# A change to a kernel

A Trainium2 kernel in raw Bass. Each change is traced through the code before it is run; then its result is given, and at the end why.

## The inputs

From the reference program:

~~~python
D_MODEL = 1024
BATCH = 1
SEQ = 256
DEPTH = 2
D_MIX = D_MODEL
POOL_WIDTH = D_MIX // 4
POOL_WINDOWS = (2, 4, 8, 16)
POOL_GROUP = POOL_WIDTH // len(POOL_WINDOWS)
QK_NOPE = 128
QK_ROPE = 64
V_HEAD = 128
ATTN_WIDTH = D_MIX - POOL_WIDTH
N_HEADS = ATTN_WIDTH // V_HEAD
Q_LORA = 384
KV_LORA = 256
IN_WIDTH = POOL_WIDTH + Q_LORA + KV_LORA + QK_ROPE
ROPE_THETA = 10000.0
Q_BLOCK = 128
N_EXPERTS = 64
TOP_K = 8
N_GROUPS = 8
TOPK_GROUPS = 4
D_EXPERT = D_MODEL // 4
ROUTED_SCALE = 2.5
DISPATCH_BLOCK = 256
DEEPNORM_ALPHA = (2.0 * DEPTH) ** 0.25
DEEPNORM_BETA = (8.0 * DEPTH) ** -0.25
LN_EPS = 1e-5
RMS_EPS = 1e-6
kernel_name = "hybrid_pool_mla_moe_deepnorm_adaln"
_drawn_inputs = setup_inputs
def setup_inputs(seed: int = 0) -> dict:
    key = jax.random.key(seed)
    ks = jax.random.split(key, 26)
    L, D, E, F = DEPTH, D_MODEL, N_EXPERTS, D_EXPERT
    def nrm(k, shape, scale):
        return jax.random.normal(k, shape, jnp.float32) * scale
    return {
        "x": nrm(ks[0], (BATCH, SEQ, D), 1.0),
        "c": nrm(ks[1], (BATCH, D), 1.0),
        "positions": (jnp.arange(SEQ, dtype=jnp.int32)[None, :]
                      + jax.random.randint(ks[2], (BATCH, 1), 0, 4096, dtype=jnp.int32)),
        "w_ada": nrm(ks[3], (L, D, 6 * D), D ** -0.5),
        "b_ada": nrm(ks[4], (L, 6 * D), 0.01),
        "w_in": nrm(ks[5], (L, D, IN_WIDTH), D ** -0.5),
        "q_norm_g": 1.0 + nrm(ks[6], (L, Q_LORA), 0.01),
        "kv_norm_g": 1.0 + nrm(ks[7], (L, KV_LORA), 0.01),
        "w_uq": nrm(ks[8], (L, Q_LORA, N_HEADS * (QK_NOPE + QK_ROPE)), Q_LORA ** -0.5),
        "w_ukv": nrm(ks[9], (L, KV_LORA, N_HEADS * (QK_NOPE + V_HEAD)), KV_LORA ** -0.5),
        "w_pool": nrm(ks[10], (L, len(POOL_WINDOWS), POOL_GROUP, POOL_GROUP), POOL_GROUP ** -0.5),
        "pool_scale": 1.0 + nrm(ks[11], (L, POOL_WIDTH), 0.1),
        "w_out": nrm(ks[12], (L, D_MIX, D), DEEPNORM_BETA * D_MIX ** -0.5),
        "ln1_g": 1.0 + nrm(ks[13], (L, D), 0.01),
        "ln1_b": nrm(ks[14], (L, D), 0.01),
        "w_router": nrm(ks[15], (L, D, E), D ** -0.5),
        "router_bias": nrm(ks[16], (L, E), 0.01),
        "w_exp_gate": nrm(ks[17], (L, E, D, F), D ** -0.5),
        "w_exp_up": nrm(ks[18], (L, E, D, F), D ** -0.5),
        "w_exp_down": nrm(ks[19], (L, E, F, D), DEEPNORM_BETA * F ** -0.5),
        "w_sh_gate": nrm(ks[20], (L, D, F), D ** -0.5),
        "w_sh_up": nrm(ks[21], (L, D, F), D ** -0.5),
        "w_sh_down": nrm(ks[22], (L, F, D), DEEPNORM_BETA * F ** -0.5),
        "ln2_g": 1.0 + nrm(ks[23], (L, D), 0.01),
        "ln2_b": nrm(ks[24], (L, D), 0.01),
    }
def setup_inputs(seed=0):
    import zlib
    import numpy as np
    out = dict(_drawn_inputs(seed))
    spreads = {}
    factors = {'q_norm_g': 7.072, 'kv_norm_g': 4.11}
    for name, (base, spread) in spreads.items():
        noise = np.random.default_rng([zlib.crc32(name.encode()), seed]).standard_normal(out[name].shape)
        drawn = base * np.exp(spread * noise) if base else spread * noise
        out[name] = __import__('jax').numpy.asarray(drawn.astype(out[name].dtype))
    for name, factor in factors.items():
        out[name] = (out[name] * factor).astype(out[name].dtype)
    return out
~~~

## The kernel

This version passes the check below. Parts that the changes do not touch are left out, as marked.

~~~python
from contextlib import ExitStack
import numpy as np
import concourse.bass as bass
from concourse import mybir
P = 128
F32 = mybir.dt.float32
F32R = mybir.dt.float32r
I32 = mybir.dt.int32
ALU = mybir.AluOpType
ACT = mybir.ActivationFunctionType
AX_X = mybir.AxisListType.X
NT = 2
T = NT * P
D = 1024
KT = D // P
L = 2
WINDOWS = (2, 4, 8, 16)
POOL = 256
QL, KVL, ROPE, NOPE, VH = 384, 256, 64, 128, 128
HALF = ROPE // 2
H = 6
INW = POOL + QL + KVL + ROPE
HW = INW // 2
QW = NOPE + ROPE
E, NG, TOPG, TOPK = 64, 8, 4, 8
F = 256
FT = F // P
UNIT = 64
RING = 4
ALPHA = (2.0 * L) ** 0.25
LN_EPS, RMS_EPS = 1e-5, 1e-6
ROUTED = 2.5
SCALE = float(QW) ** -0.5
NEG = -1e30
ADA_W = 2048
ADA_PARTS = 6 * D // ADA_W
ADA_BUFS = 4
ADA_USES = ADA_PARTS * KT // ADA_BUFS
TWO_PI_PARTS = (6.28125, 0.0019350051879882812, 3.0199159819567396e-07)
MAGIC = 12582912.0
SLOT_W = 3 * KT * F
DVE_LINKS = 83
B0 = 1
MAXB = B0 + L * (E // 2) * (T // UNIT)
C_ID = 0
C_GATE = C_ID + P
C_MASK = C_GATE + NT * 2
C_UP = C_MASK + 3 * P
C_ONE = C_UP + P
C_IOTA = C_ONE + P
C_FREQ = C_IOTA + UNIT
C_LT = C_FREQ + HALF
C_KEY = C_LT + NG * NG
C_KEYC = C_KEY + E
C_NUM = C_KEYC + 1
C_N = C_NUM + 1
def shape_constants():
# ... lines 58 to 80 left out
    second = band[:, P:, P:].transpose(1, 0, 2).reshape(P, -1)
    return c, np.ascontiguousarray(np.concatenate([first, second], axis=1).astype(np.float32))
def decoder_trunk(nc, x, c, positions, w_ada, b_ada, w_in, q_norm_g, kv_norm_g, w_uq, w_ukv, w_pool,
                  pool_scale, w_out, ln1_g, ln1_b, w_router, router_bias, w_exp_gate, w_exp_up,
                  w_exp_down, w_sh_gate, w_sh_up, w_sh_down, ln2_g, ln2_b, consts_dram, band_dram, out):
    mod_dram = nc.dram_tensor("mod_rows", (L, 6 * D), F32, kind="Internal").ap()
    ds = bass.ds
    with ExitStack() as ctx:
        ctx.enter_context(nc.allow_non_contiguous_dma(reason="short vectors laid on partitions"))
        def sb(name, cols, dt=F32, rows=P):
            return ctx.enter_context(nc.sbuf_tensor(name, [rows, cols], dt))
        def sem(name):
            return ctx.enter_context(nc.semaphore(name))
        ring = sb("ring", RING * SLOT_W)
        w1 = sb("w1", KT * D)
        w2 = sb("w2", 4560)
        scat = ctx.enter_context(nc.sbuf_tensor("scat", [P, T + 2 * D], F32R))
# ... lines 98 to 106 left out
        colv = sb("colv", 8)
        btab = sb("btab", E // 2 + 1, I32, 1)
        otab = sb("otab", E, I32, 1)
        x3 = x_sb[:, :].rearrange("p (j d) -> p j d", j=NT)
# ... lines 111 to 123 left out
        def gate_w(s):
            return ring[:, s * SLOT_W:s * SLOT_W + KT * F].rearrange("p (k f) -> p k f", k=KT)
        def up_w(s):
            return ring[:, s * SLOT_W + KT * F:s * SLOT_W + 2 * KT * F].rearrange("p (k f) -> p k f", k=KT)
        def down_w(s):
            return ring[:, s * SLOT_W + 2 * KT * F:(s + 1) * SLOT_W].rearrange("p (k d) -> p k d", k=FT)
        def gate_up(s):
            return ring[:, s * SLOT_W:s * SLOT_W + 2 * KT * F].rearrange("p (q k f) -> p q k f", q=2, k=KT)
        ada = [ring[:, s * ADA_W:(s + 1) * ADA_W].rearrange("p (g n) -> p g n", g=4) for s in range(ADA_BUFS)]
        c32v = c32[:, :].rearrange("p (k n) -> p k n", k=KT)
# ... lines 134 to 136 left out
        def carve(n):
            at[0] += n
            return ring[:, at[0] - n:at[0]]
        proj3 = carve(NT * INW).rearrange("p (j n) -> p j n", j=NT)
        qT3 = carve(H * T).rearrange("p (h t) -> p h t", h=H)
# ... lines 142 to 158 left out
        PT = temp[:, 768:1536].rearrange("p (b n) -> p b n", b=2)
        junk = temp[:, 1536:1536 + QL]
        mt = [0]
        def moe(n):
            mt[0] += n
            return w2[:, mt[0] - n:mt[0]]
        h2p = moe(NT * D).rearrange("p (j d) -> p j d", j=NT)
        hTb = moe(KT * P).rearrange("p (k n) -> p k n", k=KT)
        ST = scat[:, 0:T]
        y_hi, y_lo = scat[:, T:T + D], scat[:, T + D:]
        S = moe(NT * P).rearrange("p (j g n) -> p j g n", j=NT, g=2)
# ... lines 170 to 172 left out
        R = moe(NT * E).rearrange("p (j e) -> p j e", j=NT)
        G = moe(NT * E).rearrange("p (j e) -> p j e", j=NT)
        Rc = moe(NT * 2).rearrange("p (j g) -> p j g", j=NT)
        Gc = const[:, C_GATE:C_GATE + NT * 2].rearrange("p (j g) -> p j g", j=NT)
        TW = P + NT * 2
# ... lines 178 to 184 left out
        def rt(i, n=NT * E):
            return temp[:, i:i + n]
        score = rt(0).rearrange("p (j e) -> p j e", j=NT)
        choice = rt(128).rearrange("p (j e) -> p j e", j=NT)
# ... lines 189 to 216 left out
        mx = small[:, 60:72].rearrange("p (h s) -> p h s", h=H)
        nmx = small[:, 72:84].rearrange("p (h s) -> p h s", h=H)
        sm = small[:, 84:96].rearrange("p (h s) -> p h s", h=H)
        rsm = small[:, 96:108].rearrange("p (h s) -> p h s", h=H)
        ubase = small[0:1, 108:109]
        cs = sb("cs", NT * ROPE)
        cosv = cs[:, 0:NT * HALF].rearrange("p (j r) -> p j r", j=NT)
        sinv = cs[:, NT * HALF:].rearrange("p (j r) -> p j r", j=NT)
        c8 = temp[0:KT, 0:P]
        ang = temp[:, 512:512 + NT * HALF].rearrange("p (j r) -> p j r", j=NT)
        turns = temp[:, 576:576 + NT * HALF].rearrange("p (j r) -> p j r", j=NT)
        red = temp[:, 640:640 + NT * HALF].rearrange("p (j r) -> p j r", j=NT)
        ps = ctx.enter_context(nc.psum_tensor("ps", [P, 8, 512], F32))
        acc3 = ps[:, 0:4, :].rearrange("p (j h) n -> p j h n", j=NT)
        B_F, B_T, B_0, B_1 = 4, 5, 6, 7
        names = """consts_in x_in c_in pos_in eps_set cT_done c32_ready bias_in ada_done mod_val_ready
        modT_done modl_ready mod_written
        rope_ready layer_ready xT_done xT_ready win_in proj_done projA_ready projD_ready ssq_ready std_ready
        lat_ready krp_ready band_in tm_done tm_ready lat_done latT_ready krT_done krT_ready vec_in wpool_in pool_done
        pool_ready w2_in jobs_done jobsA_ready jobsD_ready qr_ready qrT_done qrT_ready scores_done s_ready
        exp_ready probs_ready pT_done PT_ready pv_done pv_ready wout_in mix_done rows1_in rows2_in ln_stats
        ln_std ln_coef ln_norm h2_ready h2T_done h2T_ready router_in rbias_in logits_done esc_ready sh_up_done
        shsil_ready shmid_ready sel_ready rank_done table_ready rg_ready
        sh_landed S_ready gath_done hT_ready gu_done sil_ready mid_ready midT_done midT_ready down_done
        ST_done ST_ready y0_ready y1_ready scat_done sh_free out_done ang_ready hi_ready y_free count_ready key_ready place_ready order_done gc_ready rc_ready pro_link
        dve_link waits_passed dist_ready""".split()
        s = {n: sem(n) for n in names}
        ada_landed = [sem(f"ada_landed{i}") for i in range(ADA_BUFS)]
        ada_used = [sem(f"ada_used{i}") for i in range(ADA_BUFS)]
        w_landed = [sem(f"w_landed{i}") for i in range(RING)]
        w_free = [sem(f"w_free{i}") for i in range(RING)]
        def passed(eng):
            eng.sem_inc(s["waits_passed"], 1)
        def blocks(eng, r):
            begin = eng.value_load(btab[0:1, ds(r, 1)], min_val=B0, max_val=MAXB)
            return begin, eng.value_load(btab[0:1, ds(r + 1, 1)], min_val=B0, max_val=MAXB)
        def placed(eng, place):
            return eng.value_load(otab[0:1, ds(place, 1)], min_val=0, max_val=E - 1)
        block = ctx.enter_context(nc.Block())
        def start_counts(eng, counts="", twice="", ones=()):
            for n in counts.split():
                eng.sem_inc(s[n], B0)
            for n in twice.split():
                eng.sem_inc(s[n], 2 * B0)
            for one in ones:
                eng.sem_inc(one, 1)
        @block.sync
        def _(sp):
            sp.dma_start(c8, c.rearrange("b (k p) -> (b k) p", p=P)).then_inc(s["c_in"], 16)
            sp.dma_start(const[:, :], consts_dram).then_inc(s["consts_in"], 16)
            sp.dma_start(posi, positions.rearrange("b (j p) -> p (b j)", p=P)).then_inc(s["pos_in"], 16)
            sp.dma_start(x3, x.rearrange("b (j p) d -> p (b j) d", p=P)).then_inc(s["x_in"], 16)
            def ada_tiles(l, first, end):
                for t in range(first, end):
                    part, kt = divmod(t, KT)
                    sp.wait_ge(ada_used[t % ADA_BUFS], l * ADA_USES + t // ADA_BUFS + 1)
                    src = w_ada[ds(l, 1), kt * P:(kt + 1) * P, part * ADA_W:(part + 1) * ADA_W]
                    sp.dma_start(ada[t % ADA_BUFS], src.rearrange("a p (g n) -> p (a g) n", g=4)).then_inc(ada_landed[t % ADA_BUFS], 16)
            def ada_bias(l, part):
                src = b_ada[ds(l, 1), part * ADA_W:(part + 1) * ADA_W]
                for g in range(4):
                    sp.dma_start(mod_bias[part][32 * g:32 * g + 32, :],
                                 src[:, g * 512:(g + 1) * 512].to_broadcast([32, 512])).then_inc(s["bias_in"], 16)
            def store_mod(l, part):
                sp.wait_ge(s["mod_val_ready"], l * 3 + part + 1)
                dst = mod_dram[ds(l, 1), part * ADA_W:(part + 1) * ADA_W].rearrange("a (g n) -> (a g) n", g=4)
                sp.dma_start(dst, mod_val[part][0:P:32, :]).then_inc(s["mod_written"], 16)
                sp.wait_ge(s["mod_written"], (l * 2 + part) * 16)
            def lay(w, l):
                return w[ds(l, 1)]
            def expert(slot, l, e):
                sp.dma_start(gate_w(slot), w_exp_gate[ds(l, 1), ds(e, 1)].rearrange("a b (p k) f -> p (a b k) f", k=KT)).then_inc(w_landed[slot], 16)
                sp.dma_start(up_w(slot), w_exp_up[ds(l, 1), ds(e, 1)].rearrange("a b (p k) f -> p (a b k) f", k=KT)).then_inc(w_landed[slot], 16)
                sp.dma_start(down_w(slot), w_exp_down[ds(l, 1), ds(e, 1)].rearrange("a b (k p) d -> p (a b k) d", p=P)).then_inc(w_landed[slot], 16)
            def row(dst, src, sm_):
                sp.dma_start(dst, src.to_broadcast([P, D])).then_inc(sm_, 16)
            with sp.Fori(0, L) as l:
                def mod_row(dst, m, sm_):
                    row(dst, mod_dram[ds(l, 1), m * D:(m + 1) * D], sm_)
                sp.wait_ge(s["sh_free"], l + 1)
                ada_bias(l, 0)
# ... lines 298 to 311 left out
                for g in range(2):
                    sp.dma_start(wpool3[:, g, :], w_pool[ds(l, 1), 2 * g:2 * g + 2].rearrange("a g c d -> (a g c) d")).then_inc(s["wpool_in"], 16)
                sp.dma_start(uq3, lay(w_uq, l).rearrange("a (k p) n -> p (a k) n", p=P)).then_inc(s["w2_in"], 16)
                sp.dma_start(ukv3, lay(w_ukv, l).rearrange("a (k p) n -> p (a k) n", p=P)).then_inc(s["w2_in"], 16)
# ... lines 316 to 343 left out
                sp.wait_ge(s["table_ready"], l + 1)
                passed(sp)
                with sp.Fori(1, E // RING) as i:
                    for k in range(RING):
# ... lines 348 to 354 left out
        def _(pe):
            mm = nc.tensor.matmul
            tr = nc.tensor.transpose
            start_counts(pe, "gu_done midT_done ST_done scat_done", "gath_done down_done",
                         [s["mix_done"], s["sh_free"], *ada_used])
            pe.wait_ge(s["consts_in"], 16)
# ... lines 361 to 363 left out
            def modulation(l, part):
                for kt in range(KT):
                    t = part * KT + kt
                    pe.wait_ge(ada_landed[t % ADA_BUFS], (l * ADA_USES + t // ADA_BUFS + 1) * 16)
                    passed(pe)
                    for g in range(4):
                        last = mm(ps[32 * g:32 * g + 32, 7, :], c32v[:, kt, :], ada[t % ADA_BUFS][:, g, :],
                                  start=kt == 0, stop=kt == KT - 1)
                    last.then_inc(ada_used[t % ADA_BUFS], 1)
            with pe.Fori(0, L) as l:
# ... lines 374 to 388 left out
                for kt in range(KT):
                    pe.wait_ge(s["xT_ready"], l * KT + kt + 1)
                    for j in range(NT):
                        for half in range(2):
                            last = mm(ps[:, 2 * j + half, 0:HW], xT3[:, kt, j * P:(j + 1) * P],
                                      win3[:, kt, half * HW:(half + 1) * HW], start=kt == 0, stop=kt == KT - 1)
                last.then_inc(s["proj_done"], 1)
                modulation(l, 1)
# ... lines 397 to 418 left out
                pe.wait_ge(s["wpool_in"], (l + 1) * 32)
                passed(pe)
                for g in range(2):
                    for i in range(2):
# ... lines 423 to 428 left out
                def job_bank(n):
                    if n in (6, 7):
                        pe.wait_ge(s["jobsD_ready"], l * 2 + n - 5)
                    elif n >= 8:
                        pe.wait_ge(s["jobsA_ready"], l * 10 + n - 7)
                    return ps[:, 2 + n % 6, :]
                for j in range(NT):
                    o = job_bank(j)[:, 0:H * ROPE].rearrange("p (h r) -> p h r", h=H)
# ... lines 437 to 483 left out
                def turn_probs(h):
                    pe.wait_ge(s["probs_ready"], l * H + h + 1)
                    if h >= 2:
                        pe.wait_ge(s["PT_ready"], l * H + h - 1)
                    for i in range(3):
                        last = tr(ps[:, 6 + h % 2, i * P:(i + 1) * P], sP[:, h % 2, i * P:(i + 1) * P], ident)
                    last.then_inc(s["pT_done"], 1)
# ... lines 491 to 502 left out
                for kt in range(KT):
                    for j in range(NT):
                        for half in range(2):
                            last = mm(acc3[:, j, half, :], xT3[:, kt, j * P:(j + 1) * P],
                                      wout3[:, kt, half * 512:(half + 1) * 512], start=kt == 0, stop=kt == KT - 1)
                last.then_inc(s["mix_done"], 1)
                pe.wait_ge(s["mod_val_ready"], l * 3 + 3)
# ... lines 510 to 513 left out
                                  h2p[:, j, kt * P:(kt + 1) * P], ident)
                    if kt % 2:
                        last.then_inc(s["h2T_done"], 1)
                pe.wait_ge(s["h2T_ready"], (l + 1) * 4)
                pe.wait_ge(s["router_in"], (l + 1) * 16)
                for j in range(NT):
                    for kt in range(KT):
                        last = mm(ps[:, 4, j * E:(j + 1) * E], xT3[:, kt, j * P:(j + 1) * P], router3[:, kt, :],
                                  start=kt == 0, stop=kt == KT - 1)
                last.then_inc(s["logits_done"], 1)
                pe.wait_ge(s["sh_landed"], (l + 1) * 48)
                for w, b in ((gate_w(3), 5), (up_w(3), 6)):
                    for f in range(FT):
                        for kt in range(KT):
                            last = mm(ps[:, b, f * T:(f + 1) * T], w[:, kt, f * P:(f + 1) * P], xT3[:, kt, :],
                                      start=kt == 0, stop=kt == KT - 1)
                last.then_inc(s["sh_up_done"], 1)
                pe.wait_ge(s["sel_ready"], l + 1)
                mm(ps[:, 7, 0:E], upper, sel[:, 0, :], start=True, stop=True)
                mm(ps[:, 7, E:2 * E], ones, sel[:, 0, :], start=True, stop=False)
                mm(ps[:, 7, E:2 * E], upper, sel[:, 1, :], start=False, stop=True)
                for j in range(NT):
                    mm(ps[0:E, 7, 2 * E:3 * E], ones[:, 0:E], sel[:, j, :], start=j == 0, stop=j == 1)
                for j in range(NT):
                    last = mm(ps[0:E, 7, 3 * E:3 * E + 1], sel[:, j, :], ones[:, 0:1], start=j == 0, stop=j == 1)
                last.then_inc(s["rank_done"], 1)
                pe.wait_ge(s["shmid_ready"], l + 1)
                for f in range(FT):
                    for j in range(NT):
                        for half in range(2):
                            last = mm(acc3[:, j, half, :], shmid[:, f, j * P:(j + 1) * P],
                                      down_w(3)[:, f, half * 512:(half + 1) * 512], start=f == 0, stop=f == FT - 1)
                last.then_inc(s["sh_free"], 1)
                def gather(b, half):
                    for kt in range(4 * half, 4 * half + 4):
                        for j in range(NT):
                            last = mm(ps[:, B_0 + half, (kt % 4) * P:(kt % 4 + 1) * P], h2p[:, j, kt * P:(kt + 1) * P],
                                      S[:, j].rearrange("p g n -> p (g n)"), start=j == 0, stop=j == NT - 1)
                    last.then_inc(s["gath_done"], 1)
                pe.wait_ge(s["place_ready"], l + 1)
                passed(pe)
                mm(ps[0:1, 7, 4 * E:5 * E], ecol[0:E, 2:3], place[0:E, :], start=True, stop=True)
                mm(ps[0:1, 7, 5 * E:6 * E], const[0:E, C_NUM:C_NUM + 1], place[0:E, :], start=True, stop=True).then_inc(s["order_done"], 1)
                def turned(b):
                    for j in range(NT):
                        last = mm(ps[:, B_T, j * TW:(j + 1) * TW], S[:, j].rearrange("p g n -> p (g n)"),
                                  ident_gates, start=True, stop=True)
                    last.then_inc(s["ST_done"], 1)
                pe.wait_ge(s["table_ready"], l + 1)
                pe.wait_ge(s["shmid_ready"], l + 1)
                passed(pe)
                b0 = pe.value_load(btab[0:1, 0:1], min_val=B0, max_val=MAXB)
                pe.wait_ge(s["S_ready"], b0 + l + 1)
                gather(b0, 0)
                gather(b0, 1)
                turned(b0)
                with pe.Fori(0, E // RING) as i:
                    for q in range(2):
                        begin, end = blocks(pe, i * 2 + q)
                        slots = (2 * q, 2 * q + 1)
                        for k in slots:
                            pe.wait_ge(w_landed[k], (l * (E // RING) + i + 1) * 48)
                        passed(pe)
                        with pe.Fori(begin, end) as b:
                            pe.wait_ge(s["hT_ready"], (b + l + 1) * 2)
                            pe.wait_ge(s["y1_ready"], b)
                            passed(pe)
                            for kt in range(KT):
                                for g, k in enumerate(slots):
                                    last = mm(ps[64 * g:64 * g + 64, B_F, :].rearrange("p (q f) -> p q f", q=2),
                                              hTb[:, kt, 64 * g:64 * g + 64], gate_up(k)[:, :, kt, :],
                                              start=kt == 0, stop=kt == KT - 1)
                            last.then_inc(s["gu_done"], 1)
                            pe.wait_ge(s["S_ready"], b + l + 2)
                            pe.wait_ge(s["y0_ready"], b)
                            gather(b + 1, 0)
                            pe.wait_ge(s["mid_ready"], b + 1)
                            pe.wait_ge(s["ST_ready"], b + l + 1)
                            for f in range(FT):
                                last = tr(ps[:, B_T, f * P:(f + 1) * P], mid[:, f * P:(f + 1) * P], ident)
                            last.then_inc(s["midT_done"], 1)
                            gather(b + 1, 1)
                            def down(half, bank):
                                for f in range(FT):
                                    for g, k in enumerate(slots):
                                        last = mm(ps[64 * g:64 * g + 64, bank, :], midT[:, f, 64 * g:64 * g + 64],
                                                  down_w(k)[:, f, half * 512:(half + 1) * 512], start=f == 0, stop=f == FT - 1)
                                last.then_inc(s["down_done"], 1)
                            pe.wait_ge(s["midT_ready"], b + 1)
                            pe.wait_ge(s["hT_ready"], (b + l + 1) * 2 + 1)
                            passed(pe)
                            down(0, B_0)
                            turned(b + 1)
                            down(1, B_F)
                            for half in range(2):
                                pe.wait_ge(s[f"y{half}_ready"], b + 1)
                                for j in range(NT):
                                    for part in (y_hi, y_lo):
                                        last = mm(acc3[:, j, half, :], ST[:, j * P:(j + 1) * P],
                                                  part[:, half * 512:(half + 1) * 512], start=False, stop=True,
                                                  skip_group_check=True)
                            last.then_inc(s["scat_done"], 1)
                last = pe.value_load(btab[0:1, E // 2:E // 2 + 1], min_val=B0, max_val=MAXB)
                pe.wait_ge(s["hT_ready"], (last + l + 1) * 2)
        @block.scalar
        def _(act):
            fn = nc.scalar.activation
            start_counts(act, "sil_ready", "hT_ready")
            act.wait_ge(s["cT_done"], 1)
            fn(c32v, ps[:, 4, 0:KT].unsqueeze(2).to_broadcast([P, KT, 32]), ACT.Silu).then_inc(s["c32_ready"], 1)
            act.wait_ge(s["ang_ready"], 1)
            fn(sinv, ang, ACT.Sin)
            fn(cosv, red, ACT.Sin).then_inc(s["rope_ready"], 1)
            with act.Fori(0, L) as l:
                act.wait_ge(s["modl_ready"], l + 1)
                for kt in range(KT):
                    act.wait_ge(s["xT_done"], l * (KT // 2) + kt // 2 + 1)
                    fn(xT3[:, kt, :], ps[:, 4 + kt // 2, (kt % 2) * T:(kt % 2 + 1) * T], ACT.Identity,
                       scale=modl[:, KT + kt:KT + kt + 1], bias=modl[:, kt:kt + 1]).then_inc(s["xT_ready"], 1)
                act.wait_ge(s["proj_done"], l + 1)
                fn(proj3[:, 0, :].rearrange("p (b n) -> p b n", b=2), ps[:, 0:2, 0:HW], ACT.Copy).then_inc(s["projA_ready"], 1)
                act.wait_ge(s["projA_ready"], l + 1)
                act.wait_ge(s["projD_ready"], l + 1)
                for j in range(NT):
                    fn(junk, proj3[:, j, POOL:POOL + QL], ACT.Square, accum_out=ssq[:, j, 0:1]).then_inc(s["ssq_ready"], 1)
                    act.wait_ge(s["ssq_ready"], l * 4 + 2 * j + 1)
                    fn(junk[:, 0:KVL], proj3[:, j, POOL + QL:POOL + QL + KVL], ACT.Square, accum_out=ssq[:, j, 1:2]).then_inc(s["ssq_ready"], 1)
                    act.wait_ge(s["ssq_ready"], l * 4 + 2 * j + 2)
                fn(rms[:, :, 0], ssq[:, :, 0], ACT.Sqrt, scale=1.0 / QL, bias=eps_rms)
# ... lines 643 to 663 left out
                def exps(h):
                    act.wait_ge(s["s_ready"], l * H + h + 1)
                    fn(sP[:, h % 2, 0:P], sP[:, h % 2, 0:P], ACT.Exp, scale=SCALE, bias=nmx[:, h, 0:1], accum_out=sm[:, h, 0:1])
                    fn(sP[:, h % 2, P:3 * P], sP[:, h % 2, P:3 * P], ACT.Exp, scale=SCALE, bias=nmx[:, h, 1:2],
                       accum_out=sm[:, h, 1:2]).then_inc(s["exp_ready"], 1)
                def mixed(h):
                    act.wait_ge(s["pv_done"], l * H + h + 1)
                    fn(xT3[:, 2 + h, :], ps[:, h, 0:T], ACT.Copy).then_inc(s["pv_ready"], 1)
# ... lines 672 to 682 left out
                def norm(which):
                    act.wait_ge(s["ln_stats"], 2 * l + which + 1)
                    fn(std, mv[:, :, 1], ACT.Sqrt, bias=eps_ln).then_inc(s["ln_std"], 1)
                    act.wait_ge(s["ln_coef"], 2 * l + which + 1)
                    for j in range(NT):
                        fn(t3[:, j, :], t3[:, j, :], ACT.Identity, scale=rstd[:, j:j + 1], bias=nmr[:, j:j + 1]).then_inc(s["ln_norm"], 1)
# ... lines 689 to 695 left out
                fn(shsil, ps[:, 5, :], ACT.Silu).then_inc(s["shsil_ready"], 1)
                def gathered(b, half):
                    act.wait_ge(s["gath_done"], (b + l) * 2 + half + 1)
                    fn(hTb[:, 4 * half:4 * half + 4, :], ps[:, B_0 + half, :].rearrange("p (k n) -> p k n", k=4), ACT.Copy).then_inc(s["hT_ready"], 1)
                act.wait_ge(s["table_ready"], l + 1)
                passed(act)
                b0 = act.value_load(btab[0:1, 0:1], min_val=B0, max_val=MAXB)
                gathered(b0, 0)
                gathered(b0, 1)
                with act.Fori(0, E // 2) as r:
                    begin, end = blocks(act, r)
                    with act.Fori(begin, end) as b:
                        act.wait_ge(s["gu_done"], b + 1)
                        act.wait_ge(s["mid_ready"], b)
                        fn(sil, ps[:, B_F, 0:F], ACT.Silu).then_inc(s["sil_ready"], 1)
                        gathered(b + 1, 0)
                        gathered(b + 1, 1)
                norm(1)
        @block.gpsimd
        def _(pool):
            eng = nc.gpsimd
            start_counts(pool, "S_ready rc_ready dist_ready")
            eng.memset(eps_ln, LN_EPS)
            eng.memset(eps_rms, RMS_EPS).then_inc(s["eps_set"], 1)
            iota = const[:, C_IOTA:C_IOTA + UNIT].unsqueeze(1).unsqueeze(1).to_broadcast([P, NT, 2, UNIT])
            pool.wait_ge(s["consts_in"], 16)
            with pool.Fori(0, L) as l:
                def one_hot(count):
                    eng.tensor_tensor(S, iota, Rc.unsqueeze(3).to_broadcast([P, NT, 2, UNIT]), ALU.subtract).then_inc(s["dist_ready"], 1)
                    pool.wait_ge(s["dist_ready"], count)
                    passed(pool)
                    return eng.tensor_scalar(S, S, 0.0, None, ALU.is_equal)
                pool.wait_ge(s["table_ready"], l + 1)
                passed(pool)
                with pool.Fori(0, E // 2) as r:
                    begin, end = blocks(pool, r)
                    pool.wait_ge(s["ST_done"], begin + l)
                    pool.wait_ge(s["rc_ready"], l * (E // 2) + r + begin)
                    passed(pool)
                    for g in range(2):
                        e = placed(pool, r * 2 + g)
                        eng.tensor_copy(Gc[:, :, g:g + 1], G[:, :, ds(e, 1)])
                        last = eng.tensor_copy(Rc[:, :, g:g + 1], R[:, :, ds(e, 1)])
                    last.then_inc(s["rc_ready"], 1)
                    with pool.Fori(begin, end) as b:
                        pool.wait_ge(s["rc_ready"], l * (E // 2) + r + 1 + b)
                        pool.wait_ge(s["ST_done"], b + l)
                        one_hot(b + l + 1).then_inc(s["S_ready"], 1)
                        eng.tensor_scalar(Rc, Rc, -float(UNIT), None, ALU.add).then_inc(s["rc_ready"], 1)
                last = pool.value_load(btab[0:1, E // 2:E // 2 + 1], min_val=B0, max_val=MAXB)
                pool.wait_ge(s["rc_ready"], (l + 1) * (E // 2) + last)
                pool.wait_ge(s["ST_done"], last + l)
                one_hot(last + l + 1).then_inc(s["S_ready"], 1)
        @block.vector
        def _(dve):
            v = nc.vector
            links = [0, 0]
            start_counts(dve, "mid_ready midT_ready ST_ready y0_ready y1_ready", "hi_ready", ones=w_free)
            def plink(ins):
                links[0] += 1
                ins.then_inc(s["pro_link"], 1)
                dve.wait_ge(s["pro_link"], links[0])
            plink(v.memset(ubase, float(B0)))
            dve.wait_ge(s["pos_in"], 16)
            dve.wait_ge(s["consts_in"], 16)
            plink(v.tensor_copy(posf, posi))
            for j in range(NT):
                ins = v.tensor_scalar(ang[:, j, :], freq, posf[:, j:j + 1], None, ALU.mult)
            plink(ins)
            def reduce_angle(dst, quarter):
                plink(v.tensor_scalar(turns, ang, 0.15915494309189535, 0.25 * quarter, ALU.mult, ALU.add))
                plink(v.tensor_scalar(turns, turns, MAGIC, None, ALU.add))
                plink(v.tensor_scalar(turns, turns, -MAGIC, None, ALU.add))
                src = ang
                for part in TWO_PI_PARTS:
                    plink(v.scalar_tensor_tensor(dst, turns, -part, src, ALU.mult, ALU.add))
                    src = dst
                if quarter:
                    plink(v.tensor_scalar(dst, dst, 1.5707963267948966, None, ALU.add))
                return v.tensor_scalar(dst, dst, 3.1415925, -3.1415925, ALU.min, ALU.max)
            plink(reduce_angle(red, 1))
            reduce_angle(ang, 0).then_inc(s["ang_ready"], 1)
            dve.wait_ge(s["rope_ready"], 1)
            dve.wait_ge(s["eps_set"], 1)
            dve.wait_ge(s["c32_ready"], 1)
            dve.wait_ge(s["x_in"], 16)
            with dve.Fori(0, L) as l:
                def link(ins, own=False):
                    links[1] += 1
                    ins.then_inc(s["dve_link"], 1)
                    dve.wait_ge(s["dve_link"], l * DVE_LINKS + links[1])
                    if own:
                        passed(dve)
                def mod_value(part, plus_one):
                    dve.wait_ge(ada_used[(part * KT + KT - 1) % ADA_BUFS], l * ADA_USES + (part * KT + KT - 1) // ADA_BUFS + 2)
                    dve.wait_ge(s["bias_in"], (l * 3 + part + 1) * 64)
                    first = v.tensor_tensor(mod_val[part], ps[:, 7, :], mod_bias[part], ALU.add)
                    if plus_one is None:
                        return first
                    link(first)
                    return v.tensor_scalar(mod_val[part][plus_one, :], mod_val[part][plus_one, :], 1.0, None, ALU.add)
                dve.sem_inc(s["layer_ready"], 1)
                mod_value(0, slice(64, 128)).then_inc(s["mod_val_ready"], 1)
# ... lines 799 to 843 left out
                def scores(h):
                    dve.wait_ge(s["scores_done"], l * H + h + 1)
                    if h >= 2:
                        dve.wait_ge(s["pT_done"], l * H + h - 1)
                    link(v.tensor_tensor(sP[:, h % 2, :], ps[:, h, 0:3 * P], mask, ALU.add))
                    v.reduce_max(mx[:, h, 0:1], sP[:, h % 2, 0:P], AX_X)
                    link(v.reduce_max(mx[:, h, 1:2], sP[:, h % 2, P:3 * P], AX_X))
                    v.tensor_scalar(nmx[:, h, :], mx[:, h, :], -SCALE, None, ALU.mult).then_inc(s["s_ready"], 1)
# ... lines 852 to 935 left out
                v.tensor_scalar(R, R, -1024.0, None, ALU.add)
                dve.wait_ge(s["order_done"], l + 1)
                cnt = ps[0:1, 7, 4 * E:5 * E]
                v.tensor_copy(otab[0:1, :], ps[0:1, 7, 5 * E:6 * E])
                link(v.tensor_scalar(kcnt, cnt, UNIT + 0.5, 1.0, ALU.is_gt, ALU.add))
                for k in range(2, T // UNIT):
                    link(v.tensor_scalar(kcnt2, cnt, k * UNIT + 0.5, None, ALU.is_gt))
                    link(v.tensor_tensor(kcnt, kcnt, kcnt2, ALU.add))
                link(v.tensor_reduce(kmax, kcnt.rearrange("p (r g) -> p r g", g=2), AX_X, ALU.max))
                link(v.tensor_tensor_scan(kcum[:, 0:E // 2], ones[0:1, 0:E // 2], kmax, ubase, ALU.mult, ALU.add))
                v.tensor_copy(btab[0:1, 1:E // 2 + 1], kcum[:, 0:E // 2])
                link(v.tensor_copy(btab[0:1, 0:1], ubase))
                v.tensor_copy(ubase, kcum[:, E // 2 - 1:E // 2]).then_inc(s["table_ready"], 1)
                dve.wait_ge(s["table_ready"], l + 1)
                passed(dve)
                b0 = dve.value_load(btab[0:1, 0:1], min_val=B0, max_val=MAXB)
                def turned(b):
                    dve.wait_ge(s["ST_done"], b + l + 1)
                    passed(dve)
                    for g in range(2):
                        q = slice(g * UNIT, (g + 1) * UNIT)
                        v.tensor_scalar(gslot[q, :], ps[q, B_T, P + g:P + g + 1],
                                        ps[q, B_T, TW + P + 2 + g:TW + P + 3 + g], None, ALU.add)
                    return v.tensor_copy(ST.rearrange("p (j n) -> p j n", j=NT),
                                         ps[:, B_T, 0:NT * TW].rearrange("p (j n) -> p j n", j=NT)[:, :, 0:P])
                def parts(b, half, bank):
                    hi, lo = (y[:, half * 512:(half + 1) * 512] for y in (y_hi, y_lo))
                    dve.wait_ge(s["down_done"], b * 2 + half + 1)
                    v.tensor_copy(hi, ps[:, bank, :]).then_inc(s["hi_ready"], 1)
                    dve.wait_ge(s["hi_ready"], b * 2 + half + 1)
                    return v.tensor_tensor(lo, ps[:, bank, :], hi.bitcast(F32), ALU.subtract)
                turned(b0).then_inc(s["ST_ready"], 1)
                with dve.Fori(0, E // RING) as i:
                    for q in range(2):
                        begin, end = blocks(dve, i * 2 + q)
                        with dve.Fori(begin, end) as b:
                            dve.wait_ge(s["sil_ready"], b + 1)
                            dve.wait_ge(s["midT_done"], b)
                            dve.wait_ge(s["ST_ready"], b + l + 1)
                            passed(dve)
                            v.scalar_tensor_tensor(mid, ps[:, B_F, F:2 * F], gslot, sil, ALU.mult, ALU.mult).then_inc(s["mid_ready"], 1)
                            dve.wait_ge(s["midT_done"], b + 1)
                            dve.wait_ge(s["down_done"], b * 2)
                            v.tensor_copy(midT.rearrange("p k n -> p (k n)"), ps[:, B_T, 0:FT * P]).then_inc(s["midT_ready"], 1)
                            parts(b, 0, B_0).then_inc(s["y0_ready"], 1)
                            parts(b, 1, B_F).then_inc(s["y1_ready"], 1)
                            dve.wait_ge(s["scat_done"], b + 1)
                            turned(b + 1).then_inc(s["ST_ready"], 1)
                        for k in (2 * q, 2 * q + 1):
                            dve.sem_inc(w_free[k], 1)
                total = dve.value_load(btab[0:1, E // 2:E // 2 + 1], min_val=B0, max_val=MAXB)
                dve.wait_ge(s["scat_done"], total)
                dve.wait_ge(s["hT_ready"], (total + l + 1) * 2)
                dve.wait_ge(s["rows2_in"], (l + 1) * 48)
                norm(1)
                link(v.tensor_copy(std, rstd))
            assert links[1] == DVE_LINKS, links
            dve.sem_inc(s["layer_ready"], 1)
_INS = ["x", "c", "positions", "w_ada", "b_ada", "w_in", "q_norm_g", "kv_norm_g", "w_uq", "w_ukv", "w_pool",
        "pool_scale", "w_out", "ln1_g", "ln1_b", "w_router", "router_bias", "w_exp_gate", "w_exp_up",
        "w_exp_down", "w_sh_gate", "w_sh_up", "w_sh_down", "ln2_g", "ln2_b"]
def kernel(**inputs):
    import concourse.bacc as _bacc
    from concourse.bass_utils import run_bass_kernel_spmd as _run
    nc = _bacc.Bacc("TRN2", target_bir_lowering=False, num_devices=1)
    arrays, args = {}, []
    consts, band = shape_constants()
    for name in _INS + ["consts", "band"]:
        a = np.ascontiguousarray({"consts": consts, "band": band}[name] if name in ("consts", "band") else inputs[name])
        arrays[f"in_{name}"] = a
        args.append(nc.dram_tensor(f"in_{name}", a.shape, mybir.dt.from_np(a.dtype), kind="ExternalInput").ap())
    out = nc.dram_tensor("out_x", (1, T, D), F32, kind="ExternalOutput").ap()
    decoder_trunk(nc, *args, out)
    r = _run(nc, [arrays], core_ids=[0])
    return r.results[0]["out_x"]
~~~

## The check

Each version is built for the chip and then run in the instruction-level simulator with its race detector on. The run must end, and the outputs must be finite and agree with the reference within bounds. A version can fail by a data race, a semaphore race, a deadlock, NaN or inf, wrong values, a read of memory that it has not written, or a refusal by the build. The simulator fills memory that was never written with NaN and refuses most reads of bytes that still belong to an earlier tile.

## Change 1, to the kernel above

~~~diff
--- before.py
+++ after.py
@@ -247,9 +247,11 @@
         w_free = [sem(f"w_free{i}") for i in range(RING)]
         def passed(eng):
             eng.sem_inc(s["waits_passed"], 1)
+        def btab_value(eng, r):
+            return eng.value_load(btab[0:1, ds(r, 1)], min_val=B0, max_val=MAXB)
         def blocks(eng, r):
-            begin = eng.value_load(btab[0:1, ds(r, 1)], min_val=B0, max_val=MAXB)
-            return begin, eng.value_load(btab[0:1, ds(r + 1, 1)], min_val=B0, max_val=MAXB)
+            begin = btab_value(eng, r)
+            return begin, btab_value(eng, r + 1)
         def placed(eng, place):
             return eng.value_load(otab[0:1, ds(place, 1)], min_val=0, max_val=E - 1)
         block = ctx.enter_context(nc.Block())
@@ -544,12 +546,13 @@
                             last = mm(acc3[:, j, half, :], shmid[:, f, j * P:(j + 1) * P],
                                       down_w(3)[:, f, half * 512:(half + 1) * 512], start=f == 0, stop=f == FT - 1)
                 last.then_inc(s["sh_free"], 1)
-                def gather(b, half):
-                    for kt in range(4 * half, 4 * half + 4):
+                def gather(b, half, quarters=(0, 1)):
+                    for kt in range(4 * half + 2 * quarters[0], 4 * half + 2 * quarters[-1] + 2):
                         for j in range(NT):
                             last = mm(ps[:, B_0 + half, (kt % 4) * P:(kt % 4 + 1) * P], h2p[:, j, kt * P:(kt + 1) * P],
                                       S[:, j].rearrange("p g n -> p (g n)"), start=j == 0, stop=j == NT - 1)
-                    last.then_inc(s["gath_done"], 1)
+                    if quarters[-1] == 1:
+                        last.then_inc(s["gath_done"], 1)
                 pe.wait_ge(s["place_ready"], l + 1)
                 passed(pe)
                 mm(ps[0:1, 7, 4 * E:5 * E], ecol[0:E, 2:3], place[0:E, :], start=True, stop=True)
@@ -565,11 +568,12 @@
                 b0 = pe.value_load(btab[0:1, 0:1], min_val=B0, max_val=MAXB)
                 pe.wait_ge(s["S_ready"], b0 + l + 1)
                 gather(b0, 0)
+                turned(b0)
                 gather(b0, 1)
-                turned(b0)
                 with pe.Fori(0, E // RING) as i:
+                    end = btab_value(pe, i * 2)
                     for q in range(2):
-                        begin, end = blocks(pe, i * 2 + q)
+                        begin, end = end, btab_value(pe, i * 2 + q + 1)
                         slots = (2 * q, 2 * q + 1)
                         for k in slots:
                             pe.wait_ge(w_landed[k], (l * (E // RING) + i + 1) * 48)
@@ -585,14 +589,13 @@
                                               start=kt == 0, stop=kt == KT - 1)
                             last.then_inc(s["gu_done"], 1)
                             pe.wait_ge(s["S_ready"], b + l + 2)
-                            pe.wait_ge(s["y0_ready"], b)
-                            gather(b + 1, 0)
+                            gather(b + 1, 0, (0,))
                             pe.wait_ge(s["mid_ready"], b + 1)
                             pe.wait_ge(s["ST_ready"], b + l + 1)
                             for f in range(FT):
                                 last = tr(ps[:, B_T, f * P:(f + 1) * P], mid[:, f * P:(f + 1) * P], ident)
                             last.then_inc(s["midT_done"], 1)
-                            gather(b + 1, 1)
+                            gather(b + 1, 0, (1,))
                             def down(half, bank):
                                 for f in range(FT):
                                     for g, k in enumerate(slots):
@@ -600,13 +603,14 @@
                                                   down_w(k)[:, f, half * 512:(half + 1) * 512], start=f == 0, stop=f == FT - 1)
                                 last.then_inc(s["down_done"], 1)
                             pe.wait_ge(s["midT_ready"], b + 1)
-                            pe.wait_ge(s["hT_ready"], (b + l + 1) * 2 + 1)
-                            passed(pe)
-                            down(0, B_0)
+                            down(0, B_1)
                             turned(b + 1)
                             down(1, B_F)
+                            pe.wait_ge(s["y0_ready"], b + 1)
+                            gather(b + 1, 1)
                             for half in range(2):
-                                pe.wait_ge(s[f"y{half}_ready"], b + 1)
+                                if half == 1:
+                                    pe.wait_ge(s["y1_ready"], b + 1)
                                 for j in range(NT):
                                     for part in (y_hi, y_lo):
                                         last = mm(acc3[:, j, half, :], ST[:, j * P:(j + 1) * P],
@@ -739,12 +743,12 @@
                     last.then_inc(s["rc_ready"], 1)
                     with pool.Fori(begin, end) as b:
                         pool.wait_ge(s["rc_ready"], l * (E // 2) + r + 1 + b)
-                        pool.wait_ge(s["ST_done"], b + l)
+                        pool.wait_ge(s["gath_done"], (b + l) * 2)
                         one_hot(b + l + 1).then_inc(s["S_ready"], 1)
                         eng.tensor_scalar(Rc, Rc, -float(UNIT), None, ALU.add).then_inc(s["rc_ready"], 1)
                 last = pool.value_load(btab[0:1, E // 2:E // 2 + 1], min_val=B0, max_val=MAXB)
                 pool.wait_ge(s["rc_ready"], (l + 1) * (E // 2) + last)
-                pool.wait_ge(s["ST_done"], last + l)
+                pool.wait_ge(s["gath_done"], (last + l) * 2)
                 one_hot(last + l + 1).then_inc(s["S_ready"], 1)
         @block.vector
         def _(dve):
@@ -966,8 +970,9 @@
                     return v.tensor_tensor(lo, ps[:, bank, :], hi.bitcast(F32), ALU.subtract)
                 turned(b0).then_inc(s["ST_ready"], 1)
                 with dve.Fori(0, E // RING) as i:
+                    end = btab_value(dve, i * 2)
                     for q in range(2):
-                        begin, end = blocks(dve, i * 2 + q)
+                        begin, end = end, btab_value(dve, i * 2 + q + 1)
                         with dve.Fori(begin, end) as b:
                             dve.wait_ge(s["sil_ready"], b + 1)
                             dve.wait_ge(s["midT_done"], b)
@@ -977,7 +982,7 @@
                             dve.wait_ge(s["midT_done"], b + 1)
                             dve.wait_ge(s["down_done"], b * 2)
                             v.tensor_copy(midT.rearrange("p k n -> p (k n)"), ps[:, B_T, 0:FT * P]).then_inc(s["midT_ready"], 1)
-                            parts(b, 0, B_0).then_inc(s["y0_ready"], 1)
+                            parts(b, 0, B_1).then_inc(s["y0_ready"], 1)
                             parts(b, 1, B_F).then_inc(s["y1_ready"], 1)
                             dve.wait_ge(s["scat_done"], b + 1)
                             turned(b + 1).then_inc(s["ST_ready"], 1)
~~~

### Trace

1. The diff in order.
- `btab_value` is split out of `blocks`; same reads of `btab`.
- `gather` takes `quarters`; `gath_done` rises only with the second quarter.
- PE prologue: `turned(b0)` moves ahead of `gather(b0, 1)`.
- PE and DVE keep `end` of q=0 as `begin` of q=1.
- PE block: the `y0_ready >= b` wait goes; `gather(b+1, 0)` (bank 6) is split around the `mid` transposes.
- The `hT_ready (b+l+1)*2+1` wait and a `passed(pe)` go; `down(0)` moves from bank 6 to bank 7.
- `gather(b+1, 1)` (bank 7) moves behind `down(1)` and a wait `y0_ready >= b+1`; `y1_ready` is waited only for half 1.
- Pool: both `ST_done` waits before `one_hot` become `gath_done` waits.
- DVE: `parts(b, 0)` reads `B_1`.

2. Ranges. In trip i, `end` holds entry 2i. q=0 runs 2i to 2i+1, q=1 runs 2i+1 to 2i+2. Last trip i=15 reads entry 32; `btab` has E//2+1 = 33 entries, so it is in bounds. Can DVE overwrite `btab` during these reads? The next write follows `order_done` of the next layer, which PE raises after its loop, and DVE's own loads precede its write. The value now lives across an inner Fori, but each load gives its own value and nothing printed rewrites it.

3. Quarter arithmetic. Half 0: (0,) gives kt 0,1; (1,) gives kt 2,3. Default for half 1: range(4, 8). Columns are (kt%4)*128, so every bank is fully covered. Each 128-column piece is a closed pair start/stop. A later `start=True` clears bits of the whole bank and no data, and no other piece of that bank is still accumulating. `gath_done` still gets exactly two increments per block.

4. `gath_done` values. PE starts it at 2*B0 = 2. Layer 0, b0 = 1: after `gather(1,0)` 3, after `gather(1,1)` 4. ACT waits (1+0)*2+1 = 3 and then 4. In trip b=1 it goes to 5 and 6, ACT waiting 5 and 6. If layer 0 ends at N, blocks 1..N have been gathered: 2+2N. Layer 1 begins at b0 = N, where Pool waits (N+1)*2 = 2N+2. That is met exactly, so the counting carries over layers.

5. Is S free when Pool passes `gath_done >= (b+l)*2`? It writes version b then, so every read of version b-1 must be over. For b=2, l=0 the value is 4, raised by the last matmul of `gather(1,1)`. The other reader is `turned(1)`, which reads S and `ident_gates`. In the prologue it now precedes `gather(b0,1)`; in the loop `turned(b+1)` precedes `gather(b+1,1)` too. The Trainium skill (TensorE page) states that matmuls start and complete in program order, so the increment to 4 covers `turned(1)`. Without the prologue reorder this would have been a race; the moved line closes it.

6. Gc is also read by `turned`. Pool rewrites it only after `ST_done >= begin + l`. `ST_done` starts at 1 and is b+l+1 after `turned(b)`, so the wait means `turned(begin-1)` is done, the last user of the old gates. That wait stays. The Rc copies are behind `rc_ready`, untouched. Only PE increments `gath_done`, so the new waiter adds no ambiguous increment.

7. Bank 6. `gather(b+1, 0, (0,))` overwrites it with no `y0_ready` wait. Readers now: only ACT's `gathered(b,0)`, since `parts` left for bank 7. The top of the trip waits `hT_ready >= (b+l+1)*2`. It starts at 2 and after both copies of block 1 is 4, and (1+0+1)*2 = 4. Both banks 6 and 7 have been read out by then. ACT does not read bank 6 again before the second quarter raises `gath_done`, so the split leaves no collision during the first quarter.

8. Bank 7. `down(0, B_1)` writes it; `gathered(b,1)` was covered by that same top wait. The removed `hT_ready ...+1` protected bank 6 between gather half 0 and `down(0)`; `down(0)` no longer touches it. DVE's `parts(b,0,B_1)` waits `down_done >= 2b+1`: start 2, after `down(0)` of b=1 it is 3. Then PE touches bank 7 only after `y0_ready >= b+1`; start 1, after b=1 it is 2. The increment sits on the subtract, DVE's last read of bank 7. Closed.

9. The removed `passed(pe)`. Does anything need it? Ahead of it stands `wait_ge(midT_ready, b+1)`, and what follows is two column-tile streams, g=0 and g=1, both reading `midT`. The remaining wait stands in PE's program before both, and matmuls start in program order even across tiles. `waits_passed` has no waiter in the printed lines. The operands are float32, and `down_w` landed before the inner loop. The bank-7 condition was waited at the top of the trip, followed by a `passed`. Whether the detector wants the marker before tiled matmuls cannot be settled from print; this is residual risk, not a finding.

10. Banks 4 and 5. The transposes write bank 5 after `ST_ready >= b+l+1`. `turned(b+1)` overwrites it after `midT_ready >= b+1`, when DVE has copied it. `down(1, B_F)` follows `mid_ready >= b+1`, which is behind ACT's Silu of bank 4 and DVE's read. The next gate/up write waits `y1_ready >= b`. Prologue `turned(b0)` into bank 5 follows `shmid_ready` and `table_ready`, as before; `gather(b0,1)` into bank 7 follows `table_ready`, after DVE read the order rows.

11. Scatter. Half 0 needs `y0_ready >= b+1`: waited before the gather. Half 1 waits `y1_ready`. Both read ST of block b; DVE rewrites ST only after `scat_done >= b+1`. `y_hi`/`y_lo` are also rewritten only in the next trip, behind that wait.

12. Deadlock, trip b: PE needs S(b+1), which needs `gather(b,1)` of the previous trip or prologue. PE needs `mid`, which needs Silu(b), which follows ACT's `gathered(b,1)`, already fed. PE waits at `y0_ready`: DVE needs `down(0)`, already issued, and nothing from `gather(b+1,1)`. ACT waits for that gather while DVE proceeds without it. No cycle. Last trip: Pool's final `one_hot` waits `(last+l)*2`, reached by gathers up to last-1 in the preceding trip or by the prologue, so S(last) arrives.

13. hTb: ACT overwrites its first half after `gath_done` from the second quarter, issued after the gate/up matmuls of b. At layer end PE and DVE wait `hT_ready >= (last+l+1)*2`, which now also implies `turned(last)` is complete, so S and h2p may be reused.

14. Every changed access closes on a printed line. The riskiest is Pool's overwrite of S under `gath_done`; `turned(b + 1)` placed before `gather(b + 1, 1)` closes it. The dropped marker before tiled matmuls is the main residual doubt. The forecast is a pass.

Verdict before the run: it passes the check (chance of passing: 86 in 100).

### Result

The version passed the check.

## Why change 1 passed

A near version failed with a data race:

~~~text
RaceCondition: Single-core race (core 0)
WRITE(w2) without proper synchronization with prior op READ(w2) which is PE instruction #459, but this WRITE is only synchronized with PE instructions through #448.
Prior Instruction I-1303 :  PE Matmult out=[dt.float32@ps_set+3968:[[4096, 128], [1, 128]]] in=[dt.float32@w2_set+3072:[[4560, 128], [1, 128]], dt.float32@w2_set+896:[[4560, 128], [1, 128]]] start_tensor_calc=True stop_tensor_calc=False tile_size=(128, 128) tile_position=(0, 0) 
[cut]
~~~

From that version to this one:

~~~diff
--- before.py
+++ after.py
@@ -569,6 +569,6 @@
                 pe.wait_ge(s["S_ready"], b0 + l + 1)
                 gather(b0, 0)
+                turned(b0)
                 gather(b0, 1)
-                turned(b0)
                 with pe.Fori(0, E // RING) as i:
                     end = btab_value(pe, i * 2)
@@ -744,10 +744,10 @@
                     with pool.Fori(begin, end) as b:
                         pool.wait_ge(s["rc_ready"], l * (E // 2) + r + 1 + b)
-                        pool.wait_ge(s["ST_done"], b + l)
+                        pool.wait_ge(s["gath_done"], (b + l) * 2)
                         one_hot(b + l + 1).then_inc(s["S_ready"], 1)
                         eng.tensor_scalar(Rc, Rc, -float(UNIT), None, ALU.add).then_inc(s["rc_ready"], 1)
                 last = pool.value_load(btab[0:1, E // 2:E // 2 + 1], min_val=B0, max_val=MAXB)
                 pool.wait_ge(s["rc_ready"], (l + 1) * (E // 2) + last)
-                pool.wait_ge(s["ST_done"], last + l)
+                pool.wait_ge(s["gath_done"], (last + l) * 2)
                 one_hot(last + l + 1).then_inc(s["S_ready"], 1)
         @block.vector
~~~

The easiest place to break is Pool's overwrite of `S`. In the loop, `turned(b + 1)` and `gather(b + 1, 1)` both read `S`, and the gather is issued last.

The near version let Pool write once `ST_done` reached `b + l`. For b=3, l=0 that is 3, raised by `turned(2)` while `gather(2, 1)` may still be reading.

The message fits. PSUM offset 3968 is 7*512+384, bank 7, kt=7. w2+3072 is `S` (2048 for `h2p` plus 1024 for `hTb`), and w2+896 is `h2p` j=0, kt=7, with start set and stop not. The racing read is thus the half-1 gather. The write is named only as w2; it is likely the `one_hot` subtract.

The passing version waits `gath_done >= (b + l) * 2`. That count is 2(b+l+1) after `gather(b, 1)`, so it means the previous block's gather is done. By the TensorE page, matmuls complete in program order, so the `turned` before it is covered too. The prologue had to be reordered to match: with `turned(b0)` last, `gath_done` = 4 (b0=1, l=0) would release Pool while `turned(1)` could still read `S` (not run).

The deciding rule, from the code and that page: the wait must cover the last reader issued.

The trace in hindsight. Step 5 decided it: it counted `gath_done` 4 for b=2, listed `turned(1)` as the other reader, and used program order on PE to cover both. It judged only the missing prologue reorder as a race; the near version's race, Pool keeping the `ST_done` wait, was not described, but the same ordering answers it. Steps 4 and 12 recount correctly, (last+l)*2 included.

Step 9's open doubt, the dropped `passed(pe)` before the tiled matmuls, is settled for the checker by the pass; for the chip nothing is settled.

To carry over. When the reads of a shared buffer are reordered on one engine, check that the overwriting engine's wait covers the last read issued, in the prologue as well as in the loop.
